# A change to a kernel

A Trainium2 kernel in raw Bass. Each change is traced through the code before it is run; then its result is given, and at the end why.

## The inputs

From the reference program:

~~~python
D_MODEL = 1024
BATCH = 1
SEQ = 256
DEPTH = 2
DEC_BATCH = 1
DEC_SEQ = 512
PAST_LEN = 128
N_MIXERS = 2
N_A_LAYERS = (DEPTH + 1) // 2
N_B_LAYERS = DEPTH // 2
HA = 16
Q_LORA = 384
KV_LORA = 256
DN = 64
DR = 32
DV = 64
ROPE_THETA_A = 10000.0
HB = 16
KVB = 8
HD = 128
ROPE_THETA_B = 10000.0
GRID_W = 64
N_EXPERTS = 16
EXPERT_FF = 1024
EC_CAPACITY_FACTOR = 2
Q_BLOCK = 128
RMS_EPS = 1e-6
kernel_name = "hybrid_mla_axialgqa_ec_moe_encoder"
_drawn_inputs = setup_inputs
def setup_inputs(seed: int = 0) -> dict:
    key = jax.random.key(seed)
    ks = jax.random.split(key, 24)
    def nrm(k, shape, scale):
        return jax.random.normal(k, shape, dtype=jnp.float32) * scale
    def gain(k, shape):
        return 1.0 + 0.01 * jax.random.normal(k, shape, dtype=jnp.float32)
    D = D_MODEL
    return {
        "x_prompt": nrm(ks[0], (BATCH, SEQ, D), 1.0),
        "x_sample": nrm(ks[1], (DEC_BATCH, DEC_SEQ, D), 1.0),
        "g_attn_a": gain(ks[2], (N_A_LAYERS, D)),
        "w_in_a": nrm(ks[3], (N_A_LAYERS, D, Q_LORA + KV_LORA + DR), D ** -0.5),
        "g_q_a": gain(ks[4], (N_A_LAYERS, Q_LORA)),
        "w_uq_a": nrm(ks[5], (N_A_LAYERS, Q_LORA, HA * (DN + DR)), Q_LORA ** -0.5),
        "g_kv_a": gain(ks[6], (N_A_LAYERS, KV_LORA)),
        "w_ukv_a": nrm(ks[7], (N_A_LAYERS, KV_LORA, HA * (DN + DV)), KV_LORA ** -0.5),
        "w_o_a": nrm(ks[8], (N_A_LAYERS, HA * DV, D), (HA * DV) ** -0.5),
        "g_attn_b": gain(ks[9], (N_B_LAYERS, D)),
        "w_qkv_b": nrm(ks[10], (N_B_LAYERS, D, (HB + 2 * KVB) * HD), D ** -0.5),
        "g_qn_b": gain(ks[11], (N_B_LAYERS, HD)),
        "g_kn_b": gain(ks[12], (N_B_LAYERS, HD)),
        "w_o_b": nrm(ks[13], (N_B_LAYERS, HB * HD, D), (HB * HD) ** -0.5),
        "g_ffn": gain(ks[14], (DEPTH, D)),
        "w_router": nrm(ks[15], (DEPTH, D, N_EXPERTS), D ** -0.5),
        "w_gate": nrm(ks[16], (DEPTH, N_EXPERTS, D, EXPERT_FF), D ** -0.5),
        "w_up": nrm(ks[17], (DEPTH, N_EXPERTS, D, EXPERT_FF), D ** -0.5),
        "w_down": nrm(ks[18], (DEPTH, N_EXPERTS, EXPERT_FF, D), EXPERT_FF ** -0.5),
        "g_final": gain(ks[19], (D,)),
    }
def setup_inputs(seed=0):
    import zlib
    import numpy as np
    out = dict(_drawn_inputs(seed))
    spreads = {}
    factors = {'g_attn_a': 7.171,
     'g_q_a': 8.0,
     'g_kv_a': 8.0,
     'g_attn_b': 8.0,
     'g_qn_b': 8.0,
     'g_kn_b': 8.0,
     'g_ffn': 3.274,
     'g_final': 5.678}
    for name, (base, spread) in spreads.items():
        noise = np.random.default_rng([zlib.crc32(name.encode()), seed]).standard_normal(out[name].shape)
        drawn = base * np.exp(spread * noise) if base else spread * noise
        out[name] = jnp.asarray(drawn.astype(out[name].dtype))
    for name, factor in factors.items():
        out[name] = (out[name] * factor).astype(out[name].dtype)
    return out
~~~

## The kernel

This version passes the check below. Parts that the changes do not touch are left out, as marked.

~~~python
from contextlib import ExitStack
import numpy as np
import concourse.bass as bass
from concourse import mybir
F32 = mybir.dt.float32
F32R = mybir.dt.float32r
U32 = mybir.dt.uint32
ALU = mybir.AluOpType
ACT = mybir.ActivationFunctionType
AX = mybir.AxisListType
P = 128
D = 1024
KD = D // P
PROMPT, SAMPLE = 256, 512
N = PROMPT + SAMPLE
TILES = N // P
# ... lines 17 to 20 left out
Q_LORA, KV_LORA, DN, DR, DV = 384, 256, 64, 32, 64
KQ, KKV = Q_LORA // P, KV_LORA // P
W_IN = Q_LORA + KV_LORA + DR
ARENA_FREE_A = KD * W_IN + KQ * HEADS * (DN + DR) + KKV * HEADS * (DN + DV)
HD = 128
# ... lines 26 to 40 left out
def wait(engine, semaphore, count):
    if isinstance(count, int) and count <= 0:
        return
    engine.wait_ge(semaphore, count)
# ... lines 45 to 61 left out
def row_broadcast(vector):
    return vector.partition_broadcast(P)
class InputNorm:
    def __init__(self, s, x_tile_of, gain_row, xnT, psum, x, xn, junk, gain, xnT_lo=None):
        self.x_tile_of, self.gain_row, self.xnT, self.ps = x_tile_of, gain_row, xnT, psum
        self.xnT_lo = xnT_lo
        self.x, self.xn, self.junk, self.gain = x, xn, junk, gain
# ... lines 69 to 77 left out
        self.turned = s.sem("norm_turned")
        self.copied_act = s.sem("norm_copied_act")
        self.copied_dve = s.sem("norm_copied_dve")
    def act_tile(self, act, t):
        act.wait_ge(self.x_landed[t % 2], 16 * (t // 2 + 1))
        wait(act, self.ssq_ready, t)
        act.activation(self.junk, self.x[:, t % 2, :], ACT.Square,
                       accum_out=self.ssq[:, t:t + 1]).then_inc(self.ssq_ready, 1)
    def act_copy(self, act, t):
        act.wait_ge(self.turned, t + 1)
        if self.xnT_lo is None:
            act.activation(self.xnT[:, 0:KD // 2, t * P:(t + 1) * P], self.ps[:, 0, :, :],
                           ACT.Copy).then_inc(self.copied_act, 1)
        else:
            act.activation(self.xnT[:, :, t * P:(t + 1) * P], self.ps[:, :, :, :].rearrange("p b k n -> p (b k) n"),
                           ACT.Copy).then_inc(self.copied_act, 1)
    def pool_tile(self, pool, t, half):
        pool.wait_ge(self.ssq_ready, t + 1)
        pool.tensor_scalar(self.mean[:, t:t + 1], self.ssq[:, t:t + 1], 1.0 / D, EPS,
                           ALU.mult, ALU.add).then_inc(self.mean_ready, 1)
        pool.wait_ge(self.mean_ready, t + 1)
        pool.tensor_tensor(self.rstd[:, t:t + 1], self.mean[:, t:t + 1], half,
                           ALU.pow).then_inc(self.rstd_ready, 1)
    def dve_tile(self, dve, t):
        if t == 0:
            dve.wait_ge(self.gain_landed, 16)
        dve.wait_ge(self.x_landed[t % 2], 16 * (t // 2 + 1))
        dve.wait_ge(self.rstd_ready, t + 1)
        wait(dve, self.turned, t - 1)
        dve.scalar_tensor_tensor(out=self.xn[:, t % 2, :], in0=self.x[:, t % 2, :],
                                 scalar=self.rstd[:, t:t + 1], in1=self.gain,
                                 op0=ALU.mult, op1=ALU.mult).then_inc(self.xn_ready, 1)
    def dve_copy(self, dve, t):
        if self.xnT_lo is None:
            dve.wait_ge(self.turned, t + 1)
            dve.tensor_copy(self.xnT[:, KD // 2:KD, t * P:(t + 1) * P],
                            self.ps[:, 1, :, :]).then_inc(self.copied_dve, 1)
        else:
            dve.wait_ge(self.copied_act, t + 1)
            at = slice(t * P, (t + 1) * P)
            dve.tensor_tensor(self.xnT_lo[:, :, at], self.ps[:, :, :, :].rearrange("p b k n -> p (b k) n"),
                              self.xnT[:, :, at], ALU.subtract).then_inc(self.copied_dve, 1)
    def pe_tile(self, pe, t, ident):
        pe.wait_ge(self.xn_ready, t + 1)
        wait(pe, self.copied_act, t)
        wait(pe, self.copied_dve, t)
        for k in range(KD):
            last = pe.transpose(self.ps[:, k // 4, k % 4, :], self.xn[:, t % 2, k * P:(k + 1) * P], ident)
        last.then_inc(self.turned, 1)
class Core:
    def __init__(self, s, dk, dv, scale, o_dram, probs):
        self.dk, self.dv, self.scale, self.o_dram = dk, dv, scale, o_dram
        self.S = s.psum("scores", [P, 2, 2, SAMPLE])
        self.T = s.psum("probsT", [P, 2, 4, P])
        self.proj = s.psum("projected", [P, 2, SAMPLE])
# ... lines 133 to 143 left out
        self.turned = s.sem("probs_turned")
        self.copied_act = s.sem("probs_copied_act")
        self.copied_dve = s.sem("probs_copied_dve")
# ... lines 147 to 159 left out
    def pe_turn(self, pe, n, unit, ident):
        _, nk = keys_of(unit)
        for j in range(2):
# ... lines 163 to 166 left out
            last.then_inc(self.turned, 1)
    def pe_pv(self, pe, n, unit, v_of):
        key, nk = keys_of(unit)
        for j in range(2):
            pe.wait_ge(self.copied_act if j == 0 else self.copied_dve, n + 1)
# ... lines 172 to 175 left out
    def act_exp(self, act, n, unit):
        _, nk = keys_of(unit)
        act.wait_ge(self.negmax_done, n + 1)
        wait(act, self.turned, 2 * n - 2)
# ... lines 180 to 184 left out
    def act_copy(self, act, n, unit):
        _, nk = keys_of(unit)
        act.wait_ge(self.turned, 2 * n + 1)
        wait(act, self.pv_done, 2 * n - 1)
        act.activation(self.probsT[:, 0, 0:nk, :], self.T[:, 0, 0:nk, :], ACT.Copy).then_inc(self.copied_act, 1)
    def dve_max(self, dve, n, unit):
# ... lines 191 to 197 left out
        dve.tensor_scalar(self.negmax[:, unit % 2, :], self.rowmax[:, unit % 2, :], -self.scale, None,
                          ALU.mult).then_inc(self.negmax_done, 1)
    def dve_copy(self, dve, n, unit):
        _, nk = keys_of(unit)
        dve.wait_ge(self.turned, 2 * n + 2)
        wait(dve, self.pv_done, 2 * n)
        dve.tensor_copy(self.probsT[:, 1, 0:nk, :], self.T[:, 1, 0:nk, :]).then_inc(self.copied_dve, 1)
# ... lines 205 to 208 left out
    def dve_out(self, dve, g, n, unit, slot, first):
        tile, head = UNITS[unit]
        dve.wait_ge(self.rinv_done, n + 1)
        for j in range(2):
# ... lines 213 to 215 left out
            dve.tensor_scalar(self.out[:, slot, tile + j, head * self.dv:(head + 1) * self.dv],
                              self.T[:, j, 0, 0:self.dv], self.rinv[:, unit % 2, j:j + 1], None,
                              ALU.mult).then_inc(self.out_done, 1)
# ... lines 219 to 238 left out
def mla_block(nc, io, shared):
    with ExitStack() as stack:
# ... lines 241 to 243 left out
        at = KD * W_IN
# ... lines 245 to 256 left out
        half = s.sb("minus_half", [P, 2])
# ... lines 258 to 262 left out
        V = s.sb("V", [P, 2, TILES, 2 * DV])
# ... lines 264 to 266 left out
        core = Core(s, DN + DR, DV, (DN + DR) ** -0.5, io.o_a.rearrange("(t p) n -> p t n", p=P),
                    s.sb("probs", [P, 2, 2, SAMPLE]))
        norm = InputNorm(s, lambda t: token_rows(io.x_prompt, io.x_sample, t), row_broadcast(io.g_attn_a[0]),
# ... lines 270 to 273 left out
                         gain=V[:, :, :, :].rearrange("p b t n -> p (b t n)")[:, 0:D])
# ... lines 275 to 278 left out
        tables_landed = s.sem("tables_landed")
# ... lines 280 to 290 left out
        def _(sp):
            sp.dma_start(shared.ident[:, :], io.ident).then_inc(shared.ident_landed, 16)
            for t in range(2):
                sp.dma_start(norm.x[:, t, :], norm.x_tile_of(t)).then_inc(norm.x_landed[t], 16)
            sp.dma_start(norm.gain, norm.gain_row).then_inc(norm.gain_landed, 16)
            for t in range(2, 4):
                sp.wait_ge(norm.xn_ready, t - 1)
                sp.dma_start(norm.x[:, t % 2, :], norm.x_tile_of(t)).then_inc(norm.x_landed[t % 2], 16)
            sp.dma_start(w_in, io.w_in_a[0].rearrange("(k p) n -> p k n", p=P)).then_inc(w_in_landed, 16)
            sp.dma_start(c_gain[:, 0:Q_LORA], row_broadcast(io.g_q_a[0])).then_inc(tables_landed, 16)
            sp.dma_start(c_gain[:, Q_LORA:], row_broadcast(io.g_kv_a[0])).then_inc(tables_landed, 16)
            sp.dma_start(rope_tok[:, :, :, :], io.rope_a_tok).then_inc(tables_landed, 16)
            sp.dma_start(rope_T[2 * DR:, :], io.rope_a_T).then_inc(tables_landed, 16)
            for t in range(4, TILES):
                sp.wait_ge(norm.xn_ready, t - 1)
                sp.dma_start(norm.x[:, t % 2, :], norm.x_tile_of(t)).then_inc(norm.x_landed[t % 2], 16)
# ... lines 307 to 313 left out
        def _(pool):
            pool.memset(half[:, :], -0.5).then_inc(half_ready, 1)
# ... lines 316 to 318 left out
            for t in range(TILES):
                pool.wait_ge(c_squared, 2 * t + 2)
                pool.tensor_scalar(c_mean[:, t, 0:1], c_ssq[:, t, 0:1], 1.0 / Q_LORA, EPS,
                                   ALU.mult, ALU.add).then_inc(c_mean_ready, 1)
                pool.tensor_scalar(c_mean[:, t, 1:2], c_ssq[:, t, 1:2], 1.0 / KV_LORA, EPS,
                                   ALU.mult, ALU.add).then_inc(c_mean_ready, 1)
                pool.wait_ge(c_mean_ready, 2 * t + 2)
                pool.tensor_tensor(c_rstd[:, t, :], c_mean[:, t, :], half[:, :], ALU.pow).then_inc(c_rstd_ready, 1)
            pool.wait_ge(w_uq_landed, 16)
            pool.wait_ge(w_ukv_landed, 16)
            def stage(g):
# ... lines 330 to 332 left out
                for h in range(2):
                    wait(pool, piece_done, NU * g - 2 + h)
                    at = (g * 2 + h) * (DN + DR)
# ... lines 336 to 338 left out
                    pool.tensor_copy(stage_q[:, h, :, DN + DR + DR // 2:],
                                     w_uq[:, :, bass.ds(at + DN, DR // 2)]).then_inc(q_staged, 1)
# ... lines 341 to 345 left out
        def _(act):
# ... lines 347 to 367 left out
            def piece(g, slot, p):
                act.wait_ge(piece_done, NU * g + p + 1)
                if not (isinstance(g, int) and g < 2):
                    act.wait_ge(core.scores_done, NU * g - NU)
                    act.wait_ge(core.pv_done, 2 * NU * g - 2 * NU)
                bank = core.proj[:, p % 2, :]
                if p in (0, 2):
                    cols, src = (slice(0, PROMPT), bank[:, 0:PROMPT]) if p == 0 else (slice(PROMPT, N), bank)
                    act.activation(kT[0:DN, 2 * slot, cols], src[0:DN], ACT.Copy)
                    last = act.activation(kT[0:DN, 2 * slot + 1, cols], src[DN:2 * DN], ACT.Copy)
                if p == 0:
                    last = act.activation(qT[0:DN, 2 * slot, 0:PROMPT], bank[0:DN, PROMPT:], ACT.Copy)
                if p == 1:
                    act.activation(qT[0:DN, 2 * slot + 1, 0:PROMPT], bank[0:DN, 0:PROMPT], ACT.Copy)
                    last = act.activation(V[:, slot, 0:PROMPT_TILES, :].rearrange("p t n -> p (t n)"),
                                          bank[:, PROMPT:], ACT.Copy)
                if p in (3, 4):
                    last = act.activation(qT[0:DN, 2 * slot + p - 3, PROMPT:N], bank[0:DN, :], ACT.Copy)
                if p == 5:
                    last = act.activation(V[:, slot, PROMPT_TILES:, :].rearrange("p t n -> p (t n)"),
                                          bank, ACT.Copy)
# ... lines 389 to 392 left out
            def step(g, slot, first, last):
                for unit in range(NU):
                    n = g * NU + unit
                    core.act_copy(act, n, unit)
# ... lines 397 to 402 left out
        def _(dve):
            for t in range(TILES):
                norm.dve_tile(dve, t)
                if t:
                    norm.dve_copy(dve, t - 1)
            norm.dve_copy(dve, TILES - 1)
            dve.wait_ge(tables_landed, 64)
            for t in range(TILES):
# ... lines 411 to 413 left out
                dve.scalar_tensor_tensor(out=c_norm[:, t % 2, 0:Q_LORA], in0=raw[:, 0:Q_LORA],
                                         scalar=c_rstd[:, t, 0:1], in1=c_gain[:, 0:Q_LORA],
                                         op0=ALU.mult, op1=ALU.mult)
                dve.scalar_tensor_tensor(out=c_norm[:, t % 2, Q_LORA:], in0=raw[:, Q_LORA:Q_LORA + KV_LORA],
                                         scalar=c_rstd[:, t, 1:2], in1=c_gain[:, Q_LORA:],
                                         op0=ALU.mult, op1=ALU.mult).then_inc(c_normed, 1)
                r, h = raw[:, Q_LORA + KV_LORA:], DR // 2
                dve.tensor_tensor(kr[:, t % 2, 0, :], r, rope_tok[:, t, 0, :], ALU.mult).then_inc(kr_parts, 1)
                dve.tensor_tensor(kr[:, t % 2, 1, 0:h], r[:, h:], rope_tok[:, t, 1, 0:h],
                                  ALU.mult).then_inc(kr_parts, 1)
                dve.tensor_tensor(kr[:, t % 2, 1, h:], r[:, 0:h], rope_tok[:, t, 1, h:],
                                  ALU.mult).then_inc(kr_parts, 1)
# ... lines 426 to 432 left out
            def piece(g, slot, p):
# ... lines 434 to 437 left out
                bank = core.proj[:, p % 2, :]
                width = PROMPT if p < 2 else SAMPLE
                src = bank[:, PROMPT:] if p == 0 else bank[:, 0:width]
# ... lines 441 to 445 left out
                dve.tensor_tensor(qr[DN:, 0, 0:width], src[DN:DN + DR], rope_T[DN:DN + DR, cols],
                                  ALU.mult).then_inc(qr_parts, 1)
                dve.tensor_tensor(qr[DN:, 1, 0:width], src[DN + DR:], rope_T[DN + DR:, cols],
                                  ALU.mult).then_inc(qr_parts, 1)
                dve.wait_ge(qr_parts, r * 2 + 2)
                if not (isinstance(g, int) and g < 2):
# ... lines 452 to 458 left out
            def step(g, slot, first, last):
                for unit in range(NU):
                    n = g * NU + unit
                    core.dve_copy(dve, n, unit)
# ... lines 463 to 465 left out
                    core.dve_out(dve, g, n, unit, slot, first or (isinstance(g, int) and g < 2))
# ... lines 467 to 470 left out
        def _(pe):
            pe.wait_ge(shared.ident_landed, 16)
            for t in range(TILES):
                norm.pe_tile(pe, t, shared.ident[:, :])
            pe.wait_ge(w_in_landed, 16)
            def turn_c(t):
# ... lines 477 to 480 left out
                for k in range(KQ + KKV):
                    pe.transpose(cT_ps[:, k // 4, k % 4, :], c_norm[:, t % 2, k * P:(k + 1) * P], shared.ident[:, :])
                pe.transpose(cT_ps[0:DR, 1, 1, :], kr[:, t % 2, 2, :], shared.ident[:, :]).then_inc(cT_done, 1)
            for t in range(TILES):
                pe.wait_ge(norm.copied_act, t + 1)
                pe.wait_ge(norm.copied_dve, t + 1)
# ... lines 487 to 513 left out
            def piece(g, p):
# ... lines 515 to 517 left out
                bank = core.proj[:, p % 2, :]
                if p == 0:
                    keys(g, bank[:, 0:PROMPT], slice(0, PROMPT))
                    last = queries(g, 0, bank[:, PROMPT:], slice(0, PROMPT))
                if p == 1:
                    queries(g, 1, bank[:, 0:PROMPT], slice(0, PROMPT))
                    for t in range(PROMPT_TILES):
                        last = values(g, bank[:, PROMPT + t * P:PROMPT + (t + 1) * P], t)
                if p == 2:
                    last = keys(g, bank, slice(PROMPT, N))
                if p in (3, 4):
                    last = queries(g, p - 3, bank, slice(PROMPT, N))
                if p == 5:
                    for t in range(PROMPT_TILES, TILES):
                        last = values(g, bank[:, (t - PROMPT_TILES) * P:(t - PROMPT_TILES + 1) * P], t)
# ... lines 533 to 543 left out
            def step(g, slot, first, last):
                for unit in range(NU):
                    n = g * NU + unit
                    _, head = UNITS[unit]
                    core.pe_turn(pe, n, unit, shared.ident[:, :])
# ... lines 549 to 551 left out
                    core.pe_pv(pe, n, unit, lambda t: V[:, slot, t, head * DV:(head + 1) * DV])
# ... lines 553 to 558 left out
def gqa_block(nc, io, shared):
    with ExitStack() as stack:
        s = Space(nc, stack, "b_")
        arena = shared.raw.rearrange("p s n -> p (s n)")
        W = 4 * HD
# ... lines 564 to 567 left out
        squares = arena[:, KD * W:KD * W + 3 * HD].rearrange("p (h n) -> p h n", h=3)
        straight = arena[:, KD * W + 3 * HD:KD * W + 6 * HD].rearrange("p (h n) -> p h n", h=3)
        crossed = arena[:, KD * W + 6 * HD:KD * W + 9 * HD].rearrange("p (h n) -> p h n", h=3)
        raw = arena[:, KD * W + 9 * HD:KD * W + 15 * HD].rearrange("p (b h n) -> p b h n", b=2, h=3)
        probs = arena[:, KD * W + 15 * HD:KD * W + 15 * HD + 4 * SAMPLE].rearrange("p (b j n) -> p b j n", b=2, j=2)
        xnT = s.sb("xnT", [P, KD, N], F32R)
        xnT_lo = s.sb("xnT_lo", [P, KD, N], F32R)
        tables = s.sb("tables", [P, TILES, 2, 3, HD])
        half = s.sb("minus_half", [P, 3])
        ssq = s.sb("ssq", [P, 2, 3])
        mean = s.sb("mean", [P, 2, 3])
        rstd = s.sb("rstd", [P, 2, 3])
        normed = s.sb("normed", [P, 2, 3, HD])
# ... lines 581 to 592 stand in the diff
        tables_landed, tables_parts, tables_ready = s.sem("tables_landed"), s.sem("tables_parts"), s.sem("tables_ready")
        half_ready, w_high, w_split = s.sem("half_ready"), s.sem("w_high"), s.sem("w_split")
        proj_done, raw_ready, v_ready, sq_ready = s.sem("proj_done"), s.sem("raw_ready"), s.sem("v_ready"), s.sem("sq_ready")
        ssq_ready, mean_ready, rstd_ready = s.sem("ssq_ready"), s.sem("mean_ready"), s.sem("rstd_ready")
        normed_ready, straight_ready, crossed_ready = s.sem("normed_ready"), s.sem("straight_ready"), s.sem("crossed_ready")
        roped_ready, qkT_done, qkT_copied = s.sem("roped_ready"), s.sem("qkT_done"), s.sem("qkT_copied")
        block = stack.enter_context(nc.Block())
        @block.sync
        def _(sp):
            def weights(g, h):
                if not (isinstance(g, int) and g == 0):
# ... lines 604 to 606 left out
                sp.dma_start(dst[:, :, 0:2 * HD], src[:, :, bass.ds(g * 2 * HD, 2 * HD)]).then_inc(w_landed[h], 16)
                sp.dma_start(dst[:, :, 2 * HD:3 * HD],
                             src[:, :, bass.ds(g * HD + HEADS * HD, HD)]).then_inc(w_landed[h], 16)
                sp.dma_start(dst[:, :, 3 * HD:],
                             src[:, :, bass.ds(g * HD + (HEADS + KV_HEADS) * HD, HD)]).then_inc(w_landed[h], 16)
            for t in range(2):
                sp.dma_start(norm.x[:, t % 2, :], norm.x_tile_of(t)).then_inc(norm.x_landed[t], 16)
# ... lines 614 to 625 stand in the diff
                weights(g + 2, 0)
                weights(g + 2, 1)
                core.store(sp, g, slot)
            step(0, 0)
            step(1, 1)
            with sp.Fori(1, GROUPS // 2 - 1) as i:
# ... lines 632 to 634 left out
            sp.dma_start(shared.w_o_b, io.w_o_b[0].rearrange("(k p) n -> p k n", p=P)).then_inc(shared.w_o_landed, 16)
            core.store(sp, GROUPS - 2, 0)
            core.store(sp, GROUPS - 1, 1)
            for slot in range(2):
                sp.wait_ge(core.stored[slot], 16 * GROUPS // 2)
        @block.gpsimd
# ... lines 641 to 649 stand in the diff
                pool.tensor_tensor(rstd[:, t % 2, :], mean[:, t % 2, :], half[:, :], ALU.pow).then_inc(rstd_ready, 1)
                pool.wait_ge(rstd_ready, m + 1)
                wait(pool, qkT_done, m - 1)
                pool.tensor_tensor(normed[:, t % 2, :, :], raw[:, t % 2, :, :],
                                   rstd[:, t % 2, :].unsqueeze(2).to_broadcast([P, 3, HD]),
                                   ALU.mult).then_inc(normed_ready, 1)
                pool.wait_ge(normed_ready, m + 1)
# ... lines 657 to 662 stand in the diff
                for t in range(TILES):
# ... lines 664 to 674 stand in the diff
                    act.wait_ge(proj_done, g * NU - NU)
                act.activation(w_hi[:, slot, h * HALF_K:(h + 1) * HALF_K, :], w_raw[:, h],
                               ACT.Copy).then_inc(w_high, 1)
            def projected(g, slot, t):
                m = g * NU + t
                bank = core.proj[:, t % 2, :].rearrange("p (h n) -> p h n", h=4)
                act.wait_ge(proj_done, m + 1)
                wait(act, normed_ready, m - 1)
                act.activation(raw[:, t % 2, :, :], bank[:, 0:3, :], ACT.Copy).then_inc(raw_ready, 1)
                wait(act, ssq_ready, m)
                act.activation(squares, bank[:, 0:3, :], ACT.Square).then_inc(sq_ready, 1)
# ... lines 686 to 707 stand in the diff
                    n = g * NU + unit
                    core.act_copy(act, n, unit)
                    if unit == 0:
# ... lines 711 to 745 stand in the diff
                                  w_hi[:, slot, h * HALF_K:(h + 1) * HALF_K, :], ALU.subtract).then_inc(w_split, 1)
            def squared(m, t):
                dve.wait_ge(sq_ready, m + 1)
                wait(dve, mean_ready, m - 1)
                dve.tensor_reduce(ssq[:, t % 2, :], squares, AX.X, ALU.add).then_inc(ssq_ready, 1)
                dve.wait_ge(ssq_ready, m + 1)
                wait(dve, rstd_ready, m - 1)
                dve.tensor_scalar(mean[:, t % 2, :], ssq[:, t % 2, :], 1.0 / HD, EPS,
                                  ALU.mult, ALU.add).then_inc(mean_ready, 1)
            def rotate(m, t):
                dve.wait_ge(normed_ready, m + 1)
                wait(dve, roped_ready, m)
                a = normed[:, t % 2, :, :].rearrange("p h (x s n) -> p (h x) s n", x=2, s=2)
                c = crossed[:, :, :].rearrange("p h (x s n) -> p (h x) s n", x=2, s=2)
                sin = tables[:, t, 1, :, :].rearrange("p h (x s n) -> p (h x) s n", x=2, s=2)
                for side in range(2):
                    dve.tensor_tensor(c[:, :, side, :], a[:, :, 1 - side, :], sin[:, :, side, :],
                                      ALU.mult).then_inc(crossed_ready, 1)
                dve.wait_ge(crossed_ready, 2 * m + 2)
# ... lines 765 to 778 stand in the diff
                for unit in range(NU):
                    n = g * NU + unit
                    core.dve_copy(dve, n, unit)
                    core.dve_rinv(dve, n, unit)
                    if unit == 0:
                        rotate(g * NU + TILES - 1, TILES - 1)
                    elif not last:
                        rotate(g * NU + NU + unit - 1, unit - 1)
                    if not last:
                        squared(g * NU + NU + unit, unit)
                    core.dve_out(dve, g, n, unit, slot, first or (isinstance(g, int) and g < 2))
                    if not (last and unit >= NU - 2):
                        core.dve_max(dve, n + 2, (unit + 2) % NU)
                    if unit in (1, 4) and not (isinstance(g, int) and g >= GROUPS - 2):
                        split_low(g + 2, slot, unit // 4)
# ... lines 794 to 806 stand in the diff
                        pe.wait_ge(w_split, g * 2 + k // HALF_K + 1)
                    pe.matmul(out, xnT[:, k, at], w_hi[:, slot, k, :], start=(k == 0), stop=False)
# ... lines 809 to 820 stand in the diff
                tile, head = UNITS[unit]
# ... lines 822 to 831 stand in the diff
                for unit in range(NU):
                    n = g * NU + unit
                    core.pe_turn(pe, n, unit, shared.ident[:, :])
                    if not last:
# ... lines 836 to 844 stand in the diff
                        scores(g + 1, 1 - slot, unit + 2 - NU)
            loop_groups(pe, step)
    s.end()
def output_block(nc, io, shared, layer):
    with ExitStack() as stack:
        s = Space(nc, stack, f"o{layer}_")
# ... lines 851 to 855 left out
        x = s.sb("x", [P, 2, D])
        xn = s.sb("xn", [P, 2, D])
        xnT = s.sb("xnT", [P, KD, P])
        junk = s.sb("squares", [P, D])
        gain = s.sb("gain", [P, D])
        w_r = s.sb("w_router", [P, KD, EXPERTS])
        ssq, mean, rstd = s.sb("ssq", [P, TILES]), s.sb("mean", [P, TILES]), s.sb("rstd", [P, TILES])
        half = s.sb("minus_half", [P, 1])
# ... lines 864 to 884 left out
        ssq_ready, half_ready, mean_ready, rstd_ready = s.sem("ssq"), s.sem("half"), s.sem("mean"), s.sem("rstd")
# ... lines 886 to 893 left out
        def _(sp):
# ... lines 895 to 914 left out
            sp.dma_start(gain[:, :], row_broadcast(io.g_ffn[layer])).then_inc(small_landed, 16)
# ... lines 916 to 934 left out
        def _(pool):
            pool.memset(half[:, :], -0.5).then_inc(half_ready, 1)
            pool.memset(aff[:, :, :], -2.0).then_inc(pad_ready, 1)
            pool.wait_ge(half_ready, 1)
            for t in range(TILES):
                pool.wait_ge(ssq_ready, t + 1)
                pool.tensor_scalar(mean[:, t:t + 1], ssq[:, t:t + 1], 1.0 / D, EPS,
                                   ALU.mult, ALU.add).then_inc(mean_ready, 1)
                pool.wait_ge(mean_ready, t + 1)
                pool.tensor_tensor(rstd[:, t:t + 1], mean[:, t:t + 1], half[:, :], ALU.pow).then_inc(rstd_ready, 1)
        @block.scalar
        def _(act):
            def copy_oT(t, slot):
                for h in range(HALVES):
                    act.wait_ge(oT_done, HALVES * t + h + 1)
                    if not (isinstance(t, int) and t < 2):
# ... lines 951 to 966 left out
        def _(dve):
# ... lines 968 to 971 left out
            for t in range(TILES):
# ... lines 973 to 984 left out
                dve.scalar_tensor_tensor(out=xn[:, slot, :], in0=x[:, slot, :], scalar=rstd[:, t:t + 1],
                                         in1=gain[:, :], op0=ALU.mult, op1=ALU.mult).then_inc(xn_ready, 1)
# ... lines 987 to 994 left out
            dve.tensor_tensor(shifted[:, :, :], logits[:, :, :],
                              top[:, :].unsqueeze(2).to_broadcast([P, TILES, EXPERTS]), ALU.subtract).then_inc(chain, 1)
# ... lines 997 to 1002 left out
            dve.tensor_tensor(aff[:, 0:PROMPT_TILES, 0:EXPERTS], expd[:, 0:PROMPT_TILES, :],
                              inv[:, 0:PROMPT_TILES].unsqueeze(2).to_broadcast([P, PROMPT_TILES, EXPERTS]),
                              ALU.mult).then_inc(aff_ready, 1)
            dve.tensor_tensor(aff[:, :, 32:ROWS], expd[:, PROMPT_TILES:, :],
                              inv[:, PROMPT_TILES:].unsqueeze(2).to_broadcast([P, TILES - PROMPT_TILES, EXPERTS]),
                              ALU.mult).then_inc(aff_ready, 1)
            dve.wait_ge(affT_done, 1)
            dve.tensor_copy(work[:, :], aT_ps[:, :]).then_inc(choice, 1)
            for r in range(CAP_S // 8):
                rows_ = slice(0, ROWS) if r < CAP_P // 8 else slice(32, ROWS)
                at = slice(8 * r, 8 * r + 8)
                dve.wait_ge(choice, 3 * r + 1)
                dve.max(best[rows_, at], work[rows_, :]).then_inc(choice, 1)
                dve.wait_ge(choice, 3 * r + 2)
                dve.max_index(best_at[rows_, at], best[rows_, at], work[rows_, :]).then_inc(choice, 1)
                dve.wait_ge(choice, 3 * r + 3)
                dve.match_replace(work[rows_, :], best[rows_, at], work[rows_, :], -1.0).then_inc(choice, 1)
# ... lines 1020 to 1029 left out
        def _(pe):
            ident = shared.ident[:, :]
            pe.wait_ge(shared.w_o_landed, 16 * (layer + 1))
            def turn_o(t, slot):
                pe.wait_ge(o_landed[slot], 8 * (t - slot) + 16)
                for h in range(HALVES):
                    if not (isinstance(t, int) and t == 0 and h == 0):
                        pe.wait_ge(oT_copied, HALVES * t + h)
                    for k in range(KD):
                        last = pe.transpose(oT_ps[:, k // 4, k % 4, :],
                                            o_in[:, slot, (h * KD + k) * P:(h * KD + k + 1) * P], ident)
                    last.then_inc(oT_done, 1)
            def project(t, slot):
                pe.wait_ge(oT_copied, HALVES * (t + 1))
                if not (isinstance(t, int) and t == 0):
                    pe.wait_ge(x_ready, t)
                for half_ in range(2):
                    for k in range(KO):
                        last = pe.matmul(y_ps[:, half_, :], oT[:, slot, k, :],
                                         w_o[:, k, half_ * SAMPLE:(half_ + 1) * SAMPLE],
                                         start=(k == 0), stop=(k == KO - 1))
                last.then_inc(y_done, 1)
# ... lines 1052 to 1086 left out
def moe_block(nc, io, shared, layer):
    with ExitStack() as stack:
# ... lines 1089 to 1152 left out
        def _(pool):
            def gather(e, rows_ready, count):
                wait(pool, gathered, e * 16)
                wait(pool, T_done, e if isinstance(e, int) and e < 2 else e * 2 - 2)
# ... lines 1157 to 1188 left out
        def _(act):
# ... lines 1190 to 1194 left out
            def turned(dst, n):
                act.wait_ge(T_done, n)
                act.activation(dst, T_ps[:, :, 0:CAP], ACT.Copy).then_inc(T_hi, 1)
# ... lines 1198 to 1229 left out
        def _(dve):
# ... lines 1231 to 1236 left out
            def turned(dst, high_part, n):
                dve.wait_ge(T_hi, n)
                dve.tensor_tensor(dst, T_ps[:, :, 0:CAP], high_part, ALU.subtract).then_inc(T_lo, 1)
# ... lines 1240 to 1242 left out
            def step(e, parity):
                for place, slot in pieces(e):
# ... lines 1245 to 1247 left out
                    if place == 5:
# ... lines 1249 to 1251 left out
                        dve.tensor_tensor(hid[:, :], silu[:, :], up_ps[:, :], ALU.mult).then_inc(hid_ready, 1)
# ... lines 1253 to 1256 left out
        def _(pe):
            def turn(src, n):
                wait(pe, T_lo, n)
                for k in range(KD):
                    last = pe.transpose(T_ps[:, k, 0:CAP], src[:, k * P:(k + 1) * P], shared.ident[0:CAP, 0:CAP])
                last.then_inc(T_done, 1)
# ... lines 1263 to 1309 left out
def final_block(nc, io, shared):
    with ExitStack() as stack:
# ... lines 1312 to 1314 left out
        gain = s.sb("gain", [P, D])
        ssq, mean, rstd = s.sb("ssq", [P, TILES]), s.sb("mean", [P, TILES]), s.sb("rstd", [P, TILES])
        half = s.sb("minus_half", [P, 1])
# ... lines 1318 to 1322 left out
        def _(sp):
            sp.dma_start(gain[:, :], row_broadcast(io.g_final)).then_inc(gain_landed, 16)
# ... lines 1325 to 1336 left out
        def _(pool):
            pool.memset(half[:, :], -0.5).then_inc(half_ready, 1)
            pool.wait_ge(half_ready, 1)
            for t in range(TILES):
                pool.wait_ge(ssq_ready, t + 1)
                pool.tensor_scalar(mean[:, t:t + 1], ssq[:, t:t + 1], 1.0 / D, EPS,
                                   ALU.mult, ALU.add).then_inc(mean_ready, 1)
                pool.wait_ge(mean_ready, t + 1)
                pool.tensor_tensor(rstd[:, t:t + 1], mean[:, t:t + 1], half[:, :], ALU.pow).then_inc(rstd_ready, 1)
        @block.vector
        def _(dve):
            dve.wait_ge(gain_landed, 16)
            for t in range(TILES):
                dve.wait_ge(rstd_ready, t + 1)
                dve.scalar_tensor_tensor(out=y[:, t, :], in0=x[:, t, :], scalar=rstd[:, t:t + 1], in1=gain[:, :],
                                         op0=ALU.mult, op1=ALU.mult).then_inc(y_ready, 1)
# ... lines 1353 to 1358 left out
        self.g_attn_b, self.w_qkv_b, self.g_qn_b = t["g_attn_b"], t["w_qkv_b"], t["g_qn_b"]
        self.g_kn_b, self.w_o_b, self.g_ffn = t["g_kn_b"], t["w_o_b"], t["g_ffn"]
        self.w_router, self.w_gate, self.w_up = t["w_router"], t["w_gate"], t["w_up"]
        self.w_down, self.g_final, self.rope_a_tok = t["w_down"], t["g_final"], t["rope_a_tok"]
        self.rope_a_T, self.rope_b, self.ident = t["rope_a_T"], t["rope_b"], t["ident"]
# ... lines 1364 to 1368 left out
        self.io = io
        self.raw = s.sb("raw", [P, SLOTS, SLOT])
        self.raw_at = nc.sbuf_base - SLOTS * SLOT * 4
        self.ident = s.sb("ident", [P, P])
# ... lines 1373 to 1389 left out
        shared = Shared(nc, stack, io)
# ... lines 1391 to 1397 left out
def rope_constants():
# ... lines 1399 to 1406 left out
    turned = np.concatenate([ca.T, sa.T], 0)
# ... lines 1408 to 1420 left out
    arrays, io = {}, {}
# ... lines 1422 to 1424 left out
        io[name] = nc.dram_tensor(f"in_{name}", a.shape, mybir.dt.from_np(a.dtype), kind="ExternalInput").ap()
    for name, rows in (("y_prompt", PROMPT), ("y_sample", SAMPLE)):
        io[name] = nc.dram_tensor(f"out_{name}", (1, rows, D), F32, kind="ExternalOutput").ap()
# ... lines 1428 to 1434 left out
~~~

## The check

Each version is built for the chip and then run in the instruction-level simulator with its race detector on. The run must end, and the outputs must be finite and agree with the reference within bounds. A version can fail by a data race, a semaphore race, a deadlock, NaN or inf, wrong values, a read of memory that it has not written, or a refusal by the build. The simulator fills memory that was never written with NaN and refuses most reads of bytes that still belong to an earlier tile.

## Change 1, to the kernel above

~~~diff
--- before.py
+++ after.py
@@ -581,12 +581,14 @@
         qkT = s.sb("qkT", [P, 2, 3, N])
         V = s.sb("V", [P, 2, TILES, HD])
         core = Core(s, HD, HD, HD ** -0.5, io.o_b.rearrange("(t p) n -> p t n", p=P), probs)
+        out_flat = core.out[:, :, :, :].rearrange("p b t n -> p (b t n)")
         norm = InputNorm(s, lambda t: io.acc[t * P:(t + 1) * P, :], row_broadcast(io.g_attn_b[0]), xnT,
                          core.S[:, 0, :, :].rearrange("p b (k n) -> p b k n", n=P),
-                         x=core.out[:, :, :, :].rearrange("p b t n -> p b (t n)")[:, :, 0:D],
+                         x=out_flat[:, 0:2 * D].rearrange("p (b n) -> p b n", b=2),
                          xn=core.probs.rearrange("p b j n -> p b (j n)"),
                          junk=core.probsT[:, :, :, :].rearrange("p j k n -> p (j k n)"),
-                         gain=V[:, :, :, :].rearrange("p b t n -> p (b t n)")[:, 0:D], xnT_lo=xnT_lo)
+                         gain=out_flat[:, 2 * D:3 * D], xnT_lo=xnT_lo)
+        first_turns = core.T[:, :, :, :].rearrange("p b k n -> p b (k n)")
         rope = qkT[:, 1, 0:2, :].rearrange("p h (t a n) -> p (h t) a n", a=2, n=HD)
         gains = qkT[:, 1, 2, 0:2 * HD].rearrange("p (g n) -> p g n", g=2)
         w_landed = [s.sem("w_landed0"), s.sem("w_landed1")]
@@ -614,12 +616,12 @@
             sp.dma_start(norm.gain, norm.gain_row).then_inc(norm.gain_landed, 16)
             weights(0, 0)
             weights(0, 1)
+            sp.dma_start(rope[:, :, :, :], io.rope_b).then_inc(tables_landed, 16)
+            sp.dma_start(gains[:, 0, :], row_broadcast(io.g_qn_b[0])).then_inc(tables_landed, 16)
+            sp.dma_start(gains[:, 1, :], row_broadcast(io.g_kn_b[0])).then_inc(tables_landed, 16)
             for t in range(2, TILES):
                 sp.wait_ge(norm.xn_ready, t - 1)
                 sp.dma_start(norm.x[:, t % 2, :], norm.x_tile_of(t)).then_inc(norm.x_landed[t % 2], 16)
-            sp.dma_start(rope[:, :, :, :], io.rope_b).then_inc(tables_landed, 16)
-            sp.dma_start(gains[:, 0, :], row_broadcast(io.g_qn_b[0])).then_inc(tables_landed, 16)
-            sp.dma_start(gains[:, 1, :], row_broadcast(io.g_kn_b[0])).then_inc(tables_landed, 16)
             weights(1, 0)
             weights(1, 1)
             def step(g, slot):
@@ -641,9 +643,16 @@
         def _(pool):
             pool.memset(half[:, :], -0.5).then_inc(half_ready, 1)
             pool.wait_ge(half_ready, 1)
-            for t in range(TILES):
-                norm.pool_tile(pool, t, half[:, 0:1])
-            pool.wait_ge(tables_ready, 5 * 3)
+            def table(h):
+                gain = gains[:, h // 2, :]
+                pool.tensor_tensor(tables[:, :, 0, h, :], rope[:, :, 0, :],
+                                   gain.unsqueeze(1).to_broadcast([P, TILES, HD]), ALU.mult).then_inc(tables_ready, 1)
+                for axis in range(2):
+                    for side in range(2):
+                        at, other = axis * 64 + side * 32, axis * 64 + (1 - side) * 32
+                        pool.tensor_tensor(tables[:, :, 1, h, at:at + 32], rope[:, :, 1, at:at + 32],
+                                           gain[:, other:other + 32].unsqueeze(1).to_broadcast([P, TILES, 32]),
+                                           ALU.mult).then_inc(tables_ready, 1)
             def tile(m, t):
                 pool.wait_ge(mean_ready, m + 1)
                 wait(pool, normed_ready, m)
@@ -657,6 +666,14 @@
                 wait(pool, roped_ready, m)
                 pool.tensor_tensor(straight[:, :, :], normed[:, t % 2, :, :], tables[:, t, 0, :, :],
                                    ALU.mult).then_inc(straight_ready, 1)
+            norm.pool_tile(pool, 0, half[:, 0:1])
+            norm.pool_tile(pool, 1, half[:, 0:1])
+            pool.wait_ge(tables_landed, 48)
+            for h in range(3):
+                table(h)
+                norm.pool_tile(pool, 2 + h, half[:, 0:1])
+            norm.pool_tile(pool, TILES - 1, half[:, 0:1])
+            pool.wait_ge(tables_ready, 5 * 3)
             for t in range(TILES):
                 tile(t, t)
             with pool.Fori(1, GROUPS) as g:
@@ -664,11 +681,6 @@
                     tile(g * NU + t, t)
         @block.scalar
         def _(act):
-            for t in range(TILES):
-                norm.act_tile(act, t)
-                if t:
-                    norm.act_copy(act, t - 1)
-            norm.act_copy(act, TILES - 1)
             def split_high(g, slot, h):
                 act.wait_ge(w_landed[h], g * 48 + 48)
                 if not (isinstance(g, int) and g < 2):
@@ -686,22 +698,30 @@
                 if not (isinstance(g, int) and g < 2):
                     act.wait_ge(core.pv_done, 2 * NU * g - 2 * NU)
                 act.activation(V[:, slot, t, :], bank[:, 3, :], ACT.Copy).then_inc(v_ready, 1)
-            def turned(g, slot, t):
+            def turned(g, slot, t, banks):
                 m = g * NU + t
-                bank = core.proj[:, t % 2, :].rearrange("p (h n) -> p h n", h=4)
+                bank = banks[:, t % 2, :].rearrange("p (h n) -> p h n", h=4)
                 act.wait_ge(qkT_done, m + 1)
                 if not (isinstance(g, int) and g < 2):
                     act.wait_ge(core.scores_done, NU * g - NU)
                 act.activation(qkT[:, slot, :, t * P:(t + 1) * P], bank[:, 0:3, :],
                                ACT.Copy).then_inc(qkT_copied, 1)
-            split_high(0, 0, 0)
-            split_high(0, 0, 1)
-            for t in range(TILES):
-                projected(0, 0, t)
-                if t:
-                    turned(0, 0, t - 1)
-                if t in (1, 4):
-                    split_high(1, 1, t // 4)
+            norm.act_tile(act, 0)
+            norm.act_tile(act, 1)
+            for i in range(TILES + 2):
+                if i < TILES:
+                    norm.act_copy(act, i)
+                if i == 0:
+                    split_high(0, 0, 0)
+                    split_high(0, 0, 1)
+                if i + 2 < TILES:
+                    norm.act_tile(act, i + 2)
+                if 1 <= i <= TILES:
+                    projected(0, 0, i - 1)
+                if i >= 3:
+                    turned(0, 0, i - 3, first_turns)
+                if i >= TILES:
+                    split_high(1, 1, i - TILES)
             core.act_exp(act, 0, 0)
             def step(g, slot, first, last):
                 for unit in range(NU):
@@ -711,35 +731,18 @@
                         core.act_exp(act, n + 1, 1)
                         if not last:
                             projected(g + 1, 1 - slot, 0)
-                        turned(g, slot, TILES - 1)
+                        turned(g, slot, TILES - 1, core.proj)
                         continue
                     if not (last and unit == NU - 1):
                         core.act_exp(act, n + 1, (unit + 1) % NU)
                     if not last:
                         projected(g + 1, 1 - slot, unit)
-                        turned(g + 1, 1 - slot, unit - 1)
+                        turned(g + 1, 1 - slot, unit - 1, core.proj)
                     if unit in (1, 4) and not (isinstance(g, int) and g >= GROUPS - 2):
                         split_high(g + 2, slot, unit // 4)
             loop_groups_but_two(act, step)
         @block.vector
         def _(dve):
-            for t in range(TILES):
-                norm.dve_tile(dve, t)
-                if t:
-                    norm.dve_copy(dve, t - 1)
-            norm.dve_copy(dve, TILES - 1)
-            dve.wait_ge(tables_landed, 48)
-            for h in range(3):
-                gain = gains[:, h // 2, :]
-                dve.tensor_tensor(tables[:, :, 0, h, :], rope[:, :, 0, :],
-                                  gain.unsqueeze(1).to_broadcast([P, TILES, HD]), ALU.mult).then_inc(tables_ready, 1)
-                for axis in range(2):
-                    for side in range(2):
-                        at, other = axis * 64 + side * 32, axis * 64 + (1 - side) * 32
-                        dve.tensor_tensor(tables[:, :, 1, h, at:at + 32], rope[:, :, 1, at:at + 32],
-                                          gain[:, other:other + 32].unsqueeze(1).to_broadcast([P, TILES, 32]),
-                                          ALU.mult).then_inc(tables_ready, 1)
-            dve.wait_ge(tables_ready, 15)
             def split_low(g, slot, h):
                 dve.wait_ge(w_high, g * 2 + h + 1)
                 dve.tensor_tensor(w_lo[:, slot, h * HALF_K:(h + 1) * HALF_K, :], w_raw[:, h],
@@ -765,14 +768,21 @@
                 dve.wait_ge(straight_ready, m + 1)
                 dve.tensor_tensor(normed[:, t % 2, :, :], straight[:, :, :], crossed[:, :, :],
                                   ALU.add).then_inc(roped_ready, 1)
-            split_low(0, 0, 0)
-            split_low(0, 0, 1)
-            for t in range(TILES):
-                squared(t, t)
-                if t:
-                    rotate(t - 1, t - 1)
-                if t in (1, 4):
-                    split_low(1, 1, t // 4)
+            norm.dve_tile(dve, 0)
+            for i in range(TILES + 2):
+                if i + 1 < TILES:
+                    norm.dve_tile(dve, i + 1)
+                if i < TILES:
+                    norm.dve_copy(dve, i)
+                if i == 0:
+                    split_low(0, 0, 0)
+                    split_low(0, 0, 1)
+                if 1 <= i <= TILES:
+                    squared(i - 1, i - 1)
+                if 2 <= i < TILES + 1:
+                    rotate(i - 2, i - 2)
+                if i >= TILES:
+                    split_low(1, 1, i - TILES)
             core.dve_max(dve, 0, 0)
             core.dve_max(dve, 1, 1)
             def step(g, slot, first, last):
@@ -794,13 +804,14 @@
             loop_groups_but_two(dve, step)
         @block.tensor
         def _(pe):
-            for t in range(TILES):
-                norm.pe_tile(pe, t, shared.ident[:, :])
-            pe.wait_ge(norm.copied_act, TILES)
-            pe.wait_ge(norm.copied_dve, TILES)
             def project(g, slot, t):
                 m = g * NU + t
-                wait(pe, qkT_copied, m - 1)
+                if isinstance(g, int) and g == 0:
+                    pe.wait_ge(norm.copied_act, t + 1)
+                    pe.wait_ge(norm.copied_dve, t + 1)
+                    wait(pe, v_ready, m - 1)
+                else:
+                    pe.wait_ge(qkT_copied, m - 1)
                 at, out = slice(t * P, (t + 1) * P), core.proj[:, t % 2, :]
                 for k in range(KD):
                     if t == 0 and k % HALF_K == 0:
@@ -809,12 +820,15 @@
                     pe.matmul(out, xnT[:, k, at], w_lo[:, slot, k, :], start=False, stop=False)
                     last = pe.matmul(out, xnT_lo[:, k, at], w_hi[:, slot, k, :], start=False, stop=(k == KD - 1))
                 last.then_inc(proj_done, 1)
-            def turn(g, t):
+            def turn(g, t, banks):
                 m = g * NU + t
                 pe.wait_ge(roped_ready, m + 1)
-                pe.wait_ge(v_ready, m + 1)
+                if banks is first_turns:
+                    wait(pe, qkT_copied, m - 1)
+                else:
+                    pe.wait_ge(v_ready, m + 1)
                 for h in range(3):
-                    last = pe.transpose(core.proj[:, t % 2, h * HD:(h + 1) * HD], normed[:, t % 2, h, :],
+                    last = pe.transpose(banks[:, t % 2, h * HD:(h + 1) * HD], normed[:, t % 2, h, :],
                                         shared.ident[:, :])
                 last.then_inc(qkT_done, 1)
             def scores(g, slot, unit):
@@ -822,10 +836,14 @@
                 pe.wait_ge(qkT_copied, g * NU + (2 if tile < PROMPT_TILES else TILES))
                 both = qkT[:, slot, :, :]
                 core.pe_scores(pe, g * NU + unit, unit, both, both, head, 2)
-            for t in range(TILES):
-                project(0, 0, t)
-                if t:
-                    turn(0, t - 1)
+            for i in range(TILES + 2):
+                if i < TILES:
+                    norm.pe_tile(pe, i, shared.ident[:, :])
+                if 1 <= i <= TILES:
+                    project(0, 0, i - 1)
+                if i >= 3:
+                    turn(0, i - 3, first_turns)
+            pe.wait_ge(qkT_copied, TILES - 1)
             scores(0, 0, 0)
             scores(0, 0, 1)
             def step(g, slot, first, last):
@@ -836,9 +854,9 @@
                         project(g + 1, 1 - slot, unit)
                     core.pe_pv(pe, n, unit, lambda t: V[:, slot, t, :])
                     if unit == 0:
-                        turn(g, TILES - 1)
+                        turn(g, TILES - 1, core.proj)
                     elif not last:
-                        turn(g + 1, unit - 1)
+                        turn(g + 1, unit - 1, core.proj)
                     if unit < NU - 2:
                         scores(g, slot, unit + 2)
                     elif not last:
~~~

### Trace

1. Hunks in order.
- Setup: `norm.x` becomes `out_flat[:, 0:2 * D]`; the norm's gain moves from `V` to `out_flat[:, 2 * D:3 * D]`; `first_turns` is a flat view of PSUM `core.T`.
- SP: the three rope/gains DMAs move ahead of the x loads for t = 2..5.
- Pool: the table building comes here from DVE, mixed with `norm.pool_tile`.
- ACT: norm, `projected` and `turned` run as one pipeline of 8 trips; `turned` takes `banks`.
- DVE: tables and their two waits leave; norm, `squared`, `rotate` and `split_low` are pipelined.
- PE: norm transposes, `project` and `turn` are pipelined; `project` for group 0 waits on `copied_act`, `copied_dve` and `v_ready`; the first five turns go to `core.T`; one added wait on `qkT_copied`.

2. Does `out_flat` hold 3·D? The allocation of `core.out` is left out, but `dve_out` indexes `[slot, tile + j, head * dv:(head + 1) * dv]`: 2 slots, 6 tiles, 2 heads of 128, so 2·6·256 = 3072 = 3·1024 elements. x takes 0..2047 and gain 2048..3071, without overlap. The first other writer is `dve_out` in `step`, behind every `dve_tile` on DVE and behind scores that need all six norm tiles. ACT's reads of x precede `rstd_ready`, which precedes `xn_ready`. The new places are free when used.

3. Why must gain leave `V`? `projected(0, 0, 0)` writes `V[:, 0, 0, :]` at ACT trip 1, while `dve_tile(3)` has still to read gain. With gain in `out_flat`, that overlap is gone. The other norm borrowings are `xn` in `probs` and `junk` in `probsT`. The now concurrent `raw`, `squares`, `straight` and `crossed` end at `KD * W + 15 * HD`, exactly where `probs` begins. `junk` is first reused by `act_copy`/`dve_copy` in `step`, after PE has turned what ACT's exp wrote. `act_exp(0, 0)` overwrites xn only after `negmax_done`, hence after PE's scores, hence after all PE transposes of xn.

4. Rope and gains live in `qkT[:, 1]`. Prologue `turned` calls write slot 0 only. Slot 1 is first written by `turned(1, 1, 0)`, behind `roped_ready`, behind Pool's `straight`, behind Pool's `pool.wait_ge(tables_ready, 5 * 3)`. Three DMAs give 48, and `pool.wait_ge(tables_landed, 48)` is the full count. Pool operands are all SBUF, with two tensor inputs and a broadcast of the same kind as `rstd[...].to_broadcast`; none is in PSUM, which the Trainium skill (GPSIMD reference) bars from that engine.

5. DVE drops `dve.wait_ge(tables_ready, 15)`, yet `rotate` reads `tables[:, t, 1]`. Who orders that? `rotate` waits `normed_ready >= m + 1`; Pool issues its normed multiply in `tile(0)` after its own wait for 15. Each `table` gives 1 + 4 = 5 increments, three calls 15. The order passes through Pool, so the read is covered. Pool's own later read of `tables[:, t, 0]` is behind the same wait, which also satisfies the GPSIMD warning about consecutive Pool instructions.

6. PSUM. S has four 2 KiB banks, T two, proj two: eight. The norm uses S[0]'s two banks, turns use T's, projections proj's.
- proj: `project` m writes bank m % 2 after `v_ready >= m - 1`. For m = 2 that is `projected(0)` finished with its V copy, the last of its three reads of the bank. The raw copy and Square precede it on ACT, and the Trainium skill (PSUM page) calls ScalarE's queue strict FIFO. For m = 5, v_ready ≥ 4 covers tile 3, bank 1. Good.
- T: turn m waits `qkT_copied >= m - 1`; turn 2 needs 1 (turn 0 copied), turn 4 needs 3 (turn 2 copied).
- S[0]: `pe_tile(t)` waits both copies at t; DVE's subtract waits `copied_act`, so ACT and DVE never read together. Scores come after `project(0, 0, 5)` waited for 6 and 6.

7. Hand-over to `step`. `pe.wait_ge(qkT_copied, TILES - 1)` = 5 frees both T banks before `core.pe_turn`. `project(1, 1, 0)`, m = 6, waits 5; `turned(4)` sits at ACT trip 7, after `projected(4)` and `projected(5)`, so bank 0 is read. `turn(0, 5, core.proj)` writes bank 1 after v_ready ≥ 6. `project(1, 1, 1)`, m = 7, waits 6, which needs `turned(0, 0, 5, core.proj)`. ACT reads the same bank at unit 0. The bank choice agrees on both engines in every call.

8. Can the prologue lock up? The suspicious spot: Pool runs `pool_tile(5)` before `tile(0)`, while DVE's `rotate(0)` at trip 2 waits for `tile(0)`.
- `pool_tile(5)` needs `act_tile(5)`, at ACT trip 3 after `act_copy(3)` and before `projected(2)`.
- x(5) is loaded after `xn_ready >= 4`: `dve_tile(3)`, the first thing in DVE trip 2, ahead of `rotate(0)`. It needs `pool_tile(3)`, fed by `act_tile(3)` at ACT trip 1.
- `act_copy(3)` needs `pe_tile(3)`: xn_ready 4, copied_act 3, copied_dve 3; `dve_copy(2)` is also before `rotate(0)`.
- PE before it has `project(1)` only; the first turn is after `pe_tile(3)`.
- ACT before it has `projected(1)`, wanting block `ssq_ready >= 1`: `squared(0)`, DVE trip 1.
So `act_tile(5)` runs, Pool reaches `tile(0)`, and `rotate(0)` goes on.

9. First trips: `dve_tile(2)` needs rstd 3, after `table(0)`, which needs only DMAs issued without a wait since the hunk put them before `sp.wait_ge(norm.xn_ready, t - 1)`. Left behind the x loads, that would have been a cycle; moved, it is none. `split_high(0, 0, *)` needs weights already queued; `split_low(0, 0, *)` needs those.

10. Middle and last trips. ACT trip 4: `act_copy(4)` needs `pe_tile(4)`, needing `dve_tile(4)` and `dve_copy(3)` at DVE trip 3, after `rotate(0)`. PE trip 3's `turn(0)` needs `rotate(0)`; ACT's `turned(0)` follows `projected(2)`, whose `normed_ready >= 1` and `ssq_ready >= 2` (`squared(1)`, before `rotate(0)`) are met. Pool `tile(2)` needs `qkT_done >= 1`: turn 0, met. Trip 5: `squared(4)` needs `projected(4)`, which needs `project(4)`, v_ready 3; PE `turn(2)` then needs `rotate(2)`, DVE trip 4. Trip 6: PE has `project(5)`, `turn(3)`; DVE `squared(5)`, `rotate(4)`; ACT `projected(5)`, `turned(3)`, then `split_high(1, 1, 0)`. `weights(1, *)` follows x(5) on SP; its wait lines are left out, but group 0's splits are long finished. Trip 7: `turn(4)`, `turned(4)`, and the second split. `rotate(5)` and turn 5 remain for `step` unit 0, as each engine's body expects. No cycle.

11. Remaining reuses: `xn[t % 2]` waits `turned >= t - 1`; `normed[t % 2]` waits `qkT_done >= m - 1`; x slots wait for `xn_ready`. Semaphores keep one incrementing engine each, except DMA ones awaited at full totals. The arithmetic of the tables is the same product, merely on Pool.

12. Weighing: no fault was found. The riskiest new access is DVE's read of `tables` without its own wait, closed by `pool.wait_ge(tables_ready, 5 * 3)` ahead of `tile(0)` together with `dve.wait_ge(normed_ready, m + 1)`. Next is the reuse of `core.T`, closed by `pe.wait_ge(qkT_copied, TILES - 1)`. Unseen lines leave a small remainder. The forecast is that the version passes.

Verdict before the run: it passes the check (chance of passing: 88 in 100).

### Result

The version passed the check.

## Why change 1 passed

A near version failed with a data race:

~~~text
RaceCondition: Single-core race (core 0)
WRITE(b_V) without proper synchronization with prior op READ(b_V) which is DVE instruction #758, but this WRITE is only synchronized with DVE instructions through #757.
[cut]
~~~

From that version to this one:

~~~diff
--- before.py
+++ after.py
@@ -582,10 +582,11 @@
         V = s.sb("V", [P, 2, TILES, HD])
         core = Core(s, HD, HD, HD ** -0.5, io.o_b.rearrange("(t p) n -> p t n", p=P), probs)
+        out_flat = core.out[:, :, :, :].rearrange("p b t n -> p (b t n)")
         norm = InputNorm(s, lambda t: io.acc[t * P:(t + 1) * P, :], row_broadcast(io.g_attn_b[0]), xnT,
                          core.S[:, 0, :, :].rearrange("p b (k n) -> p b k n", n=P),
-                         x=core.out[:, :, :, :].rearrange("p b t n -> p b (t n)")[:, :, 0:D],
+                         x=out_flat[:, 0:2 * D].rearrange("p (b n) -> p b n", b=2),
                          xn=core.probs.rearrange("p b j n -> p b (j n)"),
                          junk=core.probsT[:, :, :, :].rearrange("p j k n -> p (j k n)"),
-                         gain=V[:, :, :, :].rearrange("p b t n -> p (b t n)")[:, 0:D], xnT_lo=xnT_lo)
+                         gain=out_flat[:, 2 * D:3 * D], xnT_lo=xnT_lo)
         first_turns = core.T[:, :, :, :].rearrange("p b k n -> p b (k n)")
         rope = qkT[:, 1, 0:2, :].rearrange("p h (t a n) -> p (h t) a n", a=2, n=HD)
~~~

The easiest place to break was the norm's gain. In the near version it lay in the first 1024 of the 1536 elements of `V`, which include all of `V[:, 0]`. The new order lets ACT run `projected(0, 0, 0)`, which writes `V[:, 0, 0, :]`, while DVE still has `dve_tile(2)` to `dve_tile(5)` to issue, each reading `self.gain`.

The V write follows `proj_done >= 1`, hence `project(0, 0, 0)`, hence `w_split` at 2: DVE through `split_low(0, 0, 1)`. The next DVE instruction is `dve_tile(2)`. That fits the message: a WRITE of `b_V` ordered only through #757, against a READ by #758. The pair is likely this one; the message does not name the functions.

The rule, from the message: a write needs an ordering behind each earlier read of those bytes. Here `gain=out_flat[:, 2 * D:3 * D]` leaves `V` altogether, and `x`, still 2 x 1024 elements, is packed into `out_flat[:, 0:2 * D]`, so the two fill the 3072 elements without overlap. In the kernel before the change, ACT ran all norm tiles before any `projected`, so the borrowing of `V` was safe. A simulator pass settles nothing about the chip.

The trace in hindsight. The forecast was right, and step 3 decided it: gain in `V` would meet the V write of `projected(0, 0, 0)`. Step 3 names `dve_tile(3)`; that read is unordered too, though the first such is `dve_tile(2)`. Step 8's "PE before it has `project(1)` only" is false: `project(0)` at trip 1 and `project(1)` at trip 2 both come before `pe_tile(3)`; no cycle results. Step 1 counts one added wait on `qkT_copied`; `turn` gains another, `wait(pe, qkT_copied, m - 1)`, which step 6 does use. The other counts recompute correctly: 15 table increments, eight PSUM banks, `qkT_copied` at 5. The wait inside `weights` is left out, and step 10 rests on it; the size of `core.out` was inferred from `dve_out`. The result settles, for the simulator, the doubts over deadlock, tables and the reuse of `core.T`.

To carry over. When phases that ran one after another are interleaved, list each buffer borrowed by the earlier phase and check whether the later phase now writes it before the last borrowed read, as `V` was written while gain was still needed.
